# A change to a kernel

A Trainium2 kernel in Tile. Each change is traced through the code before it is run; then its result is given, and at the end why.

## The inputs

From the reference program:

~~~python
D_MODEL = 2048
BATCH = 1
SEQ = 256
DEPTH = 1
D_CONV = 1024
CONV_K = 3
N_HEADS = 16
N_KV_HEADS = 4
HEAD_DIM = 64
D_ATTN = N_HEADS * HEAD_DIM
D_KV = N_KV_HEADS * HEAD_DIM
D_MIX = D_CONV + D_ATTN
D_IN = 3 * D_CONV + D_ATTN + 2 * D_KV
WINDOW = 128
ATTN_BLOCK = 128
N_GROUPS = 4
EXPERTS_PER_GROUP = 8
N_EXPERTS = N_GROUPS * EXPERTS_PER_GROUP
TOP_K = 2
D_EXPERT = 512
MOE_BLOCK = 256
PLE_DIM = 256
EPS = 1e-6
NEG_INF = -1e30
kernel_name = "hymba_conv_swa_hiermoe_ple"
_drawn_inputs = setup_inputs
def setup_inputs(seed: int = 0) -> dict:
    key = jax.random.key(seed)
    ks = jax.random.split(key, 24)
    f32 = jnp.float32
    def nrm(k, shape, scale):
        return jax.random.normal(k, shape, f32) * scale
    def gain(k, shape):
        return 1.0 + 0.02 * jax.random.normal(k, shape, f32)
    L = DEPTH
    return {
        "x": nrm(ks[0], (BATCH, SEQ, D_MODEL), 1.0),
        "p": nrm(ks[1], (DEPTH, BATCH, SEQ, PLE_DIM), 1.0),
        "norm_mix": gain(ks[2], (L, D_MODEL)),
        "w_in": nrm(ks[3], (L, D_MODEL, D_IN), D_MODEL ** -0.5),
        "conv_w": nrm(ks[4], (L, CONV_K, D_CONV), CONV_K ** -0.5),
        "q_norm": gain(ks[5], (L, HEAD_DIM)),
        "k_norm": gain(ks[6], (L, HEAD_DIM)),
        "sinks": nrm(ks[7], (L, N_HEADS), 0.5),
        "out_norm_conv": gain(ks[8], (L, D_CONV)),
        "out_norm_attn": gain(ks[9], (L, D_ATTN)),
        "w_out": nrm(ks[10], (L, D_MIX, D_MODEL), D_MIX ** -0.5),
        "norm_ffn": gain(ks[11], (L, D_MODEL)),
        "w_group": nrm(ks[12], (L, D_MODEL, N_GROUPS), D_MODEL ** -0.5),
        "b_group": nrm(ks[13], (L, N_GROUPS), 0.01),
        "w_router": nrm(ks[14], (L, D_MODEL, N_EXPERTS), D_MODEL ** -0.5),
        "b_router": nrm(ks[15], (L, N_EXPERTS), 0.01),
        "w_gate": nrm(ks[16], (L, N_EXPERTS, D_MODEL, D_EXPERT), D_MODEL ** -0.5),
        "w_up": nrm(ks[17], (L, N_EXPERTS, D_MODEL, D_EXPERT), D_MODEL ** -0.5),
        "w_down": nrm(ks[18], (L, N_EXPERTS, D_EXPERT, D_MODEL), D_EXPERT ** -0.5),
        "norm_ple": gain(ks[19], (L, D_MODEL)),
        "w_ple_gate": nrm(ks[20], (L, D_MODEL, D_MODEL), D_MODEL ** -0.5),
        "w_ple": nrm(ks[21], (L, PLE_DIM, D_MODEL), PLE_DIM ** -0.5),
    }
def setup_inputs(seed=0):
    import zlib
    import numpy as np
    out = dict(_drawn_inputs(seed))
    spreads = {}
    factors = {'q_norm': 8.535,
     'k_norm': 9.678,
     'out_norm_conv': 9.261,
     'b_group': 35.029,
     'b_router': 25.957,
     'norm_ple': 64.0,
     'sinks': 8.0,
     'out_norm_attn': 7.223,
     'norm_ffn': 4.246}
    for name, (base, spread) in spreads.items():
        noise = np.random.default_rng([zlib.crc32(name.encode()), seed]).standard_normal(out[name].shape)
        drawn = base * np.exp(spread * noise) if base else spread * noise
        out[name] = __import__('jax').numpy.asarray(drawn.astype(out[name].dtype))
    for name, factor in factors.items():
        out[name] = (out[name] * factor).astype(out[name].dtype)
    return out
~~~

## The kernel

This version passes the check below. Parts that the changes do not touch are left out, as marked.

~~~python
from contextlib import ExitStack
import concourse.bass as bass
import concourse.tile as tile
from concourse import mybir
from concourse._compat import with_exitstack
F32 = mybir.dt.float32
F32R = mybir.dt.float32r
BF16 = mybir.dt.bfloat16
I32 = mybir.dt.int32
AF = mybir.ActivationFunctionType
OP = mybir.AluOpType
AX = mybir.AxisListType
T, D = 256, 2048
DC, DA = 1024, 1024
NH, NKV, HD = 16, 4, 64
NE, NG, EPG, DE = 32, 4, 8, 512
EPS = 1e-6
BIG = 1e30
CAP = 32
NW = NE // 4
NSLOT = 23
NEG_D = -1e30
@with_exitstack
def kernel_body(ctx: ExitStack, tc: tile.TileContext, I, out):
# ... lines 25 to 30 left out
    C = ctx.enter_context(tc.tile_pool(name="const", bufs=1))
    W = ctx.enter_context(tc.tile_pool(name="work", bufs=2))
    R = ctx.enter_context(tc.tile_pool(name="ring", bufs=NSLOT))
    PS = ctx.enter_context(tc.tile_pool(name="ps", bufs=4, space=bass.MemoryType.PSUM))
    DR = ctx.enter_context(tc.tile_pool(name="dr", bufs=1, space=bass.MemoryType.DRAM))
    spill = DR.tile([2, 128, D], F32, name="spill")
    PA = ctx.enter_context(tc.tile_pool(name="pa", bufs=2, space=bass.MemoryType.PSUM))
    ctx.enter_context(tc.manual_schedule())
    used, KEEP = [0], [0]
    def reserve(n):
        KEEP[0] += n
    def alloc(shape, dt, name):
        used[0] += 1
        if name != "ld":
            KEEP[0] = max(KEEP[0] - 1, 0)
        assert used[0] <= NSLOT, (name, used, KEEP, nxt, loads[nxt[0]][0])
        return R.tile(shape, dt, name=name, tag="ring")
    loads, nxt, arrived = [], [0], {}
    def want(key, shape, src):
        loads.append((key, shape, src))
    def pump():
        while nxt[0] < len(loads) and used[0] < NSLOT - KEEP[0]:
            key, shape, src = loads[nxt[0]]
            t = alloc(shape, F32, "ld")
            for i, part in enumerate(src if isinstance(src, list) else [src]):
                nc.sync.dma_start(t[:, i] if isinstance(src, list) else t, part)
            arrived[key] = t
            nxt[0] += 1
    def free(n=1):
        used[0] -= n
        pump()
    def ps():
        return PS.tile([128, 512], F32, name="pst", tag="ps")
    def pa():
        return PA.tile([128, 2, 512], F32, name="pat", tag="pa")
    def w2(shape, name, dt=F32):
        return W.tile(shape, dt, name=name, tag="w2", bufs=6)
# ... lines 68 to 75 left out
    KORD = [2, 3, 0, 1]
# ... lines 77 to 79 left out
    def want_gu(w):
        for j4 in range(4):
            for nm, wt in (("g", w_gate), ("u", w_up)):
                for e in range(4 * w, 4 * w + 4):
                    want((nm, e, j4), [128, 4, 512],
                         wt[e].rearrange("(p j) f -> p j f", j=16)[:, 4 * j4:4 * j4 + 4, :])
    def want_d(w, c0, n):
        m = 512 // n
        for e in range(4 * w, 4 * w + 4, m):
            want(("d", e, c0), [128, m, 4, n],
                 [w_down[e + i].rearrange("(j p) n -> p j n", p=128)[:, :, c0:c0 + n] for i in range(m)])
    TC = [(0, 512), (512, 512), (1024, 512), (1536, 256), (1792, 256)]
# ... lines 92 to 98 left out
    def want_pg(c0, cn, n0):
        kn = cn // 128
        want(("pg", c0, n0), [128, kn, 2048 // kn],
             w_pg_v[:, c0 // 128:(c0 + cn) // 128, n0:n0 + 2048 // kn])
    for c0, cn in TC:
        kn = cn // 128
        for w in range(NW):
            if w == NW - 1 and (c0, cn) == TC[-1]:
                want_pg(c0, cn, 0)
            want_d(w, c0, cn)
        for n0 in range(0, D, 2048 // kn):
            if n0 or (c0, cn) != TC[-1]:
                want_pg(c0, cn, n0)
# ... lines 112 to 123 left out
    vec = C.tile([128, 128], F32, name="vec")
    vec1 = C.tile([16, 128], F32, name="vec1")
    nc.sync.dma_start(vec1, I["norm_mix"][0].rearrange("(k p) -> k p", p=128))
    pump()
    eps = C.tile([128, 1], F32, name="eps")
    nc.vector.memset(eps, EPS)
    one1 = C.tile([128, 1], F32, name="one1")
    nc.vector.memset(one1, 1.0)
    junk = C.tile([128, 1], F32, name="junk")
    nc.scalar.activation(junk, eps, AF.Sqrt)
    ij = C.tile([128, 128], F32, name="ij")
    nc.gpsimd.iota(ij, pattern=[[1, 128]], base=0, channel_multiplier=-1,
                   allow_small_or_imprecise_dtypes=True)
    ident = C.tile([128, 128], F32, name="ident")
    nc.vector.tensor_scalar(ident, ij, 0.0, None, op0=OP.is_equal)
    nc.gpsimd.dma_start(vec[88:89, 0:64], I["q_norm"])
    nc.gpsimd.dma_start(vec[88:89, 64:128], I["q_norm"])
# ... lines 141 to 147 left out
    sink = C.tile([128, NH], F32, name="sink")
    nc.gpsimd.dma_start(sink, rb(I["sinks"], NH))
    onesbd = C.tile([128, 128], F32, name="onesbd")
# ... lines 151 to 153 left out
    dist = C.tile([128, 384], F32, name="dist")
    nc.gpsimd.iota(dist[:, 0:128], pattern=[[1, 128]], base=0, channel_multiplier=-1,
                   allow_small_or_imprecise_dtypes=True)
    nc.gpsimd.iota(dist[:, 128:384], pattern=[[1, 256]], base=-128, channel_multiplier=-1,
                   allow_small_or_imprecise_dtypes=True)
    nc.gpsimd.affine_select(dist[:, 0:128], dist[:, 0:128], [[-1, 128]], OP.is_ge, NEG_D,
                            base=0, channel_multiplier=1)
# ... lines 161 to 164 left out
    slope = C.tile([128, 2, NH], F32, name="slope")
# ... lines 166 to 168 left out
    bias = C.tile([128, 36], F32, name="bias")
    nc.gpsimd.dma_start(bias[:, 0:NG], rb(I["b_group"], NG))
    nc.gpsimd.dma_start(bias[:, NG:36], rb(I["b_router"], NE))
    gffn = C.tile([128, 16], F32, name="gffn")
    nc.gpsimd.dma_start(gffn, I["norm_ffn"][0].rearrange("(p j) -> p j", j=16))
    wr = C.tile([128, 16, 36], F32, name="wr")
    nc.gpsimd.dma_start(wr[:, :, 0:NG], I["w_group"][0].rearrange("(k p) n -> p k n", p=128))
    nc.gpsimd.dma_start(wr[:, :, NG:36], I["w_router"][0].rearrange("(k p) n -> p k n", p=128))
    nsink = C.tile([128, NH], F32, name="nsink")
# ... lines 178 to 181 left out
    ss4 = C.tile([128, 2, 2], F32, name="ss4")
    rstd = C.tile([128, 4], F32, name="rstd")
# ... lines 184 to 188 left out
    nc.vector.tensor_add(rstd[:, 0:2], ss4[:, :, 0], ss4[:, :, 1])
    nc.scalar.activation(rstd[:, 2:4], rstd[:, 0:2], AF.Sqrt, bias=eps, scale=1.0 / D)
    nc.vector.reciprocal(rstd[:, 0:2], rstd[:, 2:4])
    def x_norm(h):
        hs = slice(512 * h, 512 * h + 512)
        nc.scalar.activation(xn[0][:, hs], xt[0][:, hs], AF.Copy, scale=rstd[:, 0:1])
        nc.vector.tensor_scalar(xn[1][:, hs], xt[1][:, hs], rstd[:, 1:2], None, op0=OP.mult)
    gmx = C.tile([128, 16], F32, name="gmx")
    vT = C.tile([128, 96], F32, name="vT")
# ... lines 198 to 201 left out
    gqk = C.tile([128, 1], F32, name="gqk")
    def vec_cols():
        pv = ps()
        nc.tensor.transpose(pv[:, 0:90], vec[0:90, :], ident[0:90, 0:90])
        nc.vector.tensor_copy(vT[:, 0:90], pv[:, 0:90])
        nc.vector.scalar_tensor_tensor(gqk, vT[:, 88:89], HD ** -0.5, vT[:, 89:90], op0=OP.mult, op1=OP.mult)
        nc.gpsimd.tensor_mul(wr, wr, g_ffn_k[:, :, None].to_broadcast([128, 16, 36]))
    def x_split(k2):
        pt = ps()
        for kk in range(2):
            k = 2 * k2 + kk
            for i in range(2):
                nc.tensor.transpose(pt[:, 256 * kk + 128 * i:256 * kk + 128 * i + 128],
                                    xn[i][:, 128 * k:128 * k + 128], ident)
        for kk in range(2):
            k = 2 * k2 + kk
            src = pt[:, 256 * kk:256 * kk + 256]
            xh, xl = xs[k // 4][:, k % 4, 0:256], xs[k // 4][:, k % 4, 256:512]
            nc.scalar.activation(xh, src, AF.Copy, scale=gmx[:, k:k + 1])
            nc.vector.scalar_tensor_tensor(xl, src, gmx[:, k:k + 1], xh.bitcast(F32),
                                           op0=OP.mult, op1=OP.subtract)
# ... lines 223 to 225 left out
    AHEAD = 3
    def split(i, src, shape):
        t = wsl[i % len(wsl)].rearrange("p (a s b) -> p a s b", a=shape[0], s=2)
        nc.scalar.copy(t[:, :, 0], src)
        nc.vector.tensor_sub(t[:, :, 1], src, t[:, :, 0].bitcast(F32))
        wsp[i] = t
    def prep(i):
        if i >= len(granules):
            return
        kind, a, b, q = granules[i]
        if kind == "in":
            split(i, arrived[a, b][:, 4 * q:4 * q + 4, :], [4, 256])
        else:
            split(i, arrived["wo", a, b][:, 2 * q:2 * q + 2, :], [2, 512])
        if q == 1:
            free()
    def keep_warm(n):
        for _ in range(n):
            nc.tensor.matmul(ps(), ident, wr.rearrange("p k n -> p (k n)")[:, 0:512], start=True, stop=True)
    bgq, deferred = [], []
    def defer(n, fn):
        deferred.append([n, fn])
    def run_deferred():
        for d in deferred:
            d[0] -= 1
        while deferred and deferred[0][0] <= 0:
            deferred.pop(0)[1]()
    def bg():
        while bgq:
            try:
                next(bgq[0])
                return
            except StopIteration:
                bgq.pop(0)
    def drain():
        while bgq:
            bg()
    def halves(pt, dst):
        lo = w2([128, 2, 256], "lo")
        nc.scalar.copy(lo, pt[:, :, 256:512])
        nc.vector.tensor_add(dst, pt[:, :, 0:256], lo)
    def k_norm():
# ... lines 268 to 270 left out
        vec_cols()
        pt = ps()
        nc.tensor.matmul(pt, onesbd, sq, start=True, stop=True)
        yield
        rs = w2([128, 2, 256], "rs")
        nc.scalar.activation(rs, pt.rearrange("p (a b) -> p a b", a=2), AF.Sqrt, bias=eps, scale=1.0 / HD)
        yield
        for b in range(2):
# ... lines 279 to 283 left out
    rq = C.tile([128, 2, NH], F32, name="rq")
    prq = [None]
    def q_sums(u):
# ... lines 287 to 290 left out
        if u == 0:
            prq[0] = ps()
        pv = prq[0][:, 0:32].rearrange("p (t h) -> p t h", t=2)
        for b in range(2):
            for tt in range(2):
                h = 4 * u + 2 * b
                nc.tensor.matmul(pv[:, tt, h:h + 2], sq[:, b, 128 * tt:128 * tt + 128], onesbd[:, 0:128:64],
                                 start=True, stop=True)
        yield
        if u == 3:
            nc.scalar.activation(rq, pv, AF.Sqrt, bias=eps, scale=1.0 / HD)
            nc.vector.reciprocal(rq, rq)
            nc.vector.tensor_mul(rq, rq, slope[:, 1, None, :].to_broadcast([128, 2, NH]))
    def attention():
# ... lines 305 to 309 left out
        def scores(b):
            kb, kh = b // 4, (b // 2) % 2
            sp[b] = [ps(), ps()]
            for s in range(2):
                rows = slice(64 * s, 64 * s + 64)
                kk = (kT if kh == s else kS)[rows, kb, :]
                nc.tensor.matmul(sp[b][s][:, 0:128], qT[rows, b, 0:128], kk[:, 0:128], start=True, stop=True)
                nc.tensor.matmul(sp[b][s][:, 128:384], qT[rows, b, 128:256], kk, start=True, stop=True)
        def softmax(b):
            S = Sb[:, b % 2]
# ... lines 320 to 324 left out
            sm = W.tile([128, 2, 12], F32, name="sm")
# ... lines 326 to 334 left out
        def exps(b):
            S, sm = Sb[:, b % 2], sms[b]
            nm, den, es = sm[:, :, 4:6], sm[:, :, 6:8], sm[:, :, 8:10]
            for s in range(2):
                for n, a, m in ((0, 0, 128), (1, 128, 256)):
                    nc.scalar.activation(S[:, s, a:a + m], S[:, s, a:a + m], AF.Exp, bias=nm[:, s, n:n + 1],
                                         scale=2.0 ** (-(2 * b + s + 1) / 2.0), accum_out=den[:, s, n:n + 1])
            nc.scalar.activation(es, es, AF.Exp)
        def normalize(b):
            S, sm = Sb[:, b % 2], sms.pop(b)
            den, es = sm[:, :, 6:8], sm[:, :, 8:10]
            nc.vector.tensor_add(den, den, es)
            nc.vector.reciprocal(den, den)
            for n, a, m in ((0, 0, 128), (1, 128, 256)):
                nc.gpsimd.tensor_mul(S[:, :, a:a + m], S[:, :, a:a + m],
                                     den[:, :, n:n + 1].to_broadcast([128, 2, m]))
        def transposes(b):
            S = Sb[:, b % 2]
            tp[b] = [ps(), ps()]
            for s in range(2):
                for c3 in range(3):
                    cs = slice(128 * c3, 128 * c3 + 128)
                    nc.tensor.transpose(tp[b][s][:, cs], S[:, s, cs], ident)
        def tcopy(b):
            pT = pTb[(b // 2) % 2]
            nc.scalar.copy(pT[:, 2 * (b % 2), :], tp[b][0][:, 0:384])
            nc.vector.tensor_copy(pT[:, 2 * (b % 2) + 1, :], tp[b][1][:, 0:384])
        def values(g):
            pT = pTb[g % 2]
            py = ps()
            pyv = py.rearrange("p (b t) -> p b t", b=2)
            vs = slice(HD * g, HD * g + HD)
            for i in range(2):
                for s in range(2):
                    rows = slice(64 * s, 64 * s + 64)
                    if i == 0:
                        nc.tensor.matmul(pyv[rows], V[:, 0, vs], pT[:, s:4:2, 0:256], start=True, stop=False)
                    else:
                        nc.tensor.matmul(pyv[rows, :, 128:256], V[:, 1, vs], pT[:, s:4:2, 256:384],
                                         start=False, stop=True)
            return pyv
        for t in range(11):
# ... lines 377 to 381 left out
            if 0 <= t - 1 < 8:
                exps(t - 1)
            pyv = values((t - 3) // 2) if t - 3 >= 0 and t % 2 == 0 else None
            yield
            if 0 <= t - 1 < 8:
                normalize(t - 1)
            if pyv is not None:
                y = w2([128, 2, 256], "y")
                nc.vector.tensor_copy(y, pyv)
# ... lines 391 to 398 left out
    def mixed(kb, y, sacc, gcol, eng):
        sq = w2([128, 2, 256], "sq")
        eng.tensor_mul(sq, y, y)
        eng.tensor_add(sacc, sacc, sq)
        def parts():
            for b in range(2):
                nc.scalar.activation(y[:, b], y[:, b], AF.Copy, scale=gcol((kb + b) % 8))
            m = mx[kb // 4]
            ms = slice(kb % 4, kb % 4 + 2)
            nc.scalar.copy(m[:, ms, 0:256], y)
            nc.gpsimd.tensor_sub(m[:, ms, 256:512], y, m[:, ms, 0:256].bitcast(F32))
        defer(1, parts)
    conv_st = {}
    def evac_in(name, pt):
        if name == "k":
            halves(pt, kT)
            bgq.append(k_norm())
        elif name == "v":
            halves(pt, V)
        elif name[0] == "q":
            u = int(name[1])
            halves(pt, qT[:, 2 * u:2 * u + 2, :])
            bgq.append(q_sums(u))
            if u == 3:
                bgq.append(attention())
        elif name[0] == "c":
            conv_st["c"] = w2([128, 2, 256], "cS")
            halves(pt, conv_st["c"])
        elif name[0] == "h":
            cp = int(name[1])
            hS = w2([128, 2, 256], "hS")
# ... lines 430 to 432 left out
            def taps():
                z = w2([128, 2, 256], "z")
                for b in range(2):
                    cb = 2 * cp + b
                    nc.scalar.activation(z[:, b, :], u[:, b, 2:258], AF.Copy, scale=cw(2, cb))
                for k in (1, 0):
                    for b in range(2):
                        nc.vector.scalar_tensor_tensor(z[:, b, :], u[:, b, k:k + 256], cw(k, 2 * cp + b),
                                                       z[:, b, :], op0=OP.mult, op1=OP.add)
                conv_st["z"] = z
            defer(1, taps)
        else:
            cp = int(name[1])
            if cp % 2 == 0:
# ... lines 447 to 449 left out
            nc.vector.tensor_mul(y, y, conv_st["z"])
            mixed(2 * cp, y, sqc, g_oc, nc.vector if cp == 3 else nc.gpsimd)
    rac = C.tile([128, 2, 2], F32, name="rac")
    lgp = [None, None]
    ssq = C.tile([128, 2, 4], F32, name="ssq")
    def out_norms():
        pt = ps()
        for i, acc_ in enumerate((sqa, sqc)):
            for tt in range(2):
# ... lines 459 to 462 left out
        nc.scalar.activation(rac, pt[:, 0:4].rearrange("p (i t) -> p i t", i=2), AF.Sqrt, bias=eps,
                             scale=1.0 / 1024)
        nc.vector.reciprocal(rac, rac)
        for tt in range(2):
            lgp[tt] = ps()
    def router_chunk(c):
        hT = w2([128, 4, 128], "hT"), w2([128, 4, 128], "hT")
        pts = []
        yield
        for tt in range(2):
            pt = ps()
            pts.append(pt)
            for kk in range(4):
                k = 4 * c + kk
                nc.tensor.transpose(pt[:, 128 * kk:128 * kk + 128], xt[tt][:, 128 * k:128 * k + 128], ident)
        yield
        for tt in range(2):
            (nc.vector.tensor_copy if tt else nc.scalar.copy)(hT[tt].rearrange("p a b -> p (a b)"), pts[tt])
        for tt in range(2):
            scr = w2([128, 512], "scr")
# ... lines 483 to 485 left out
        for tt in range(2):
# ... lines 487 to 489 left out
    def evac_out(c, part, pt):
        cs = slice(512 * c, 512 * c + 512)
        for tt in range(2):
            nc.vector.scalar_tensor_tensor(xt[tt][:, cs], pt[:, tt], rac[:, part, tt:tt + 1], xt[tt][:, cs],
                                           op0=OP.mult, op1=OP.add)
        if part == 1:
            bgq.append(router_chunk(c))
    def products(i, pt):
        ws = wsp.pop(i)
        kind, name, hf, q = granules[i]
        if kind == "in":
            for kk in range(4):
                k = 8 * hf + 4 * q + kk
                xk = xs[k // 4][:, k % 4, :]
                first, last = k == 0, k == 15
                if name == "v":
                    for tt in range(2):
                        tsl = slice(128 * tt, 128 * tt + 128)
                        nc.tensor.matmul(pt[:, tt, :], xk[:, tsl], ws[:, kk].rearrange("p a b -> p (a b)"),
                                         start=first, stop=False)
                        nc.tensor.matmul(pt[:, tt, 0:256], xk[:, 256 + 128 * tt:384 + 128 * tt], ws[:, kk, 0],
                                         start=False, stop=last)
                else:
                    for b in range(2):
                        bs = slice(128 * b, 128 * b + 128)
                        nc.tensor.matmul(pt[:, b, :], ws[:, kk, 0, bs], xk, start=first, stop=False)
                        nc.tensor.matmul(pt[:, b, 0:256], ws[:, kk, 1, bs], xk[:, 0:256],
                                         start=False, stop=last)
            return
        k4 = hf
        for tt in range(2):
            for kk in range(2):
                b = 2 * q + kk
                first = k4 in (0, 2) and b == 0
                last = k4 in (1, 3) and b == 3
                mh = mx[k4][:, b, 128 * tt:128 * tt + 128]
                ml = mx[k4][:, b, 256 + 128 * tt:384 + 128 * tt]
                nc.tensor.matmul(pt[:, tt], mh, ws[:, kk, 0], start=first, stop=False)
                nc.tensor.matmul(pt[:, tt], mh, ws[:, kk, 1], start=False, stop=False)
                nc.tensor.matmul(pt[:, tt], ml, ws[:, kk, 0], start=False, stop=last)
    pv1 = ps()
    nc.tensor.transpose(pv1[:, 0:16], vec1, ident[0:16, 0:16])
    nc.vector.tensor_copy(gmx, pv1[:, 0:16])
    x_norm(0)
# ... lines 534 to 543 left out
    pt = None
    RES = {"q1": 5, "q3": 1, "b1": 1}
    n_in = len(cols) * 4
    for i, (kind, a, b, q) in enumerate(granules):
        if i < n_in:
            start, stop = i % 4 == 0, i % 4 == 3
        else:
            start, stop = (i - n_in) % 4 == 0, (i - n_in) % 4 == 3
        if i == len(granules) - 12:
            reserve(4)
        if start:
            pt = pa()
        products(i, pt)
        if i < 2:
# ... lines 558 to 562 left out
        run_deferred()
        if stop and kind == "in":
            evac_in(a, pt)
            if a in RES:
                reserve(RES[a])
        elif stop:
            evac_out(a, 0 if b in (2, 3) else 1, pt)
        if i == n_in:
            assert not bgq
            bgq.append(out_norms())
            free(6)
        bg()
# ... lines 575 to 577 left out
    rt = C.tile([128, 2, 8], F32, name="rt")
    rs2, gw, m1, m2, w1, w2c = (rt[:, :, i:i + 1] for i in range(6))
    nc.vector.tensor_reduce(rs2, ssq, axis=AX.X, op=OP.add)
    nc.scalar.activation(rs2, rs2, AF.Sqrt, bias=eps, scale=1.0 / D)
    nc.vector.reciprocal(rs2, rs2)
    L = C.tile([128, 2, 36], F32, name="L")
    for tt in range(2):
        nc.vector.scalar_tensor_tensor(L[:, tt], lgp[tt][:, 0:36], rs2[:, tt], bias, op0=OP.mult, op1=OP.add)
    iot = C.tile([128, 32], F32, name="iot")
    nc.gpsimd.iota(iot, pattern=[[1, 32]], base=0, channel_multiplier=0, allow_small_or_imprecise_dtypes=True)
    iob = iot[:, None, :].to_broadcast([128, 2, 32])
    Lg, Le = L[:, :, 0:NG], L[:, :, NG:36]
    gt = C.tile([128, 2, 16], F32, name="gt")
    gm, t1 = rt[:, :, 6:7], rt[:, :, 7:8]
    et = C.tile([128, 5, 2, 32], F32, name="et")
    def first_max(src, n, mcol, tmp, oh):
        nc.vector.tensor_reduce(mcol, src, axis=AX.X, op=OP.max)
        nc.vector.tensor_tensor(tmp, src, mcol.to_broadcast([128, 2, n]), op=OP.is_equal)
        nc.vector.scalar_tensor_tensor(tmp, tmp, -100.0, iob[:, :, 0:n], op0=OP.mult, op1=OP.add)
        nc.vector.tensor_reduce(t1, tmp, axis=AX.X, op=OP.min)
        nc.vector.tensor_tensor(oh, tmp, t1.to_broadcast([128, 2, n]), op=OP.is_equal)
# ... lines 599 to 609 left out
    asg = C.tile([128, 2, 32], BF16, name="asg")
    nc.vector.tensor_add(asg, oh1, oh2)
    tri = C.tile([128, 2, 128], BF16, name="tri")
    nc.vector.tensor_scalar(tri[:, 0], ij, 0.0, None, op0=OP.is_gt)
    nc.vector.memset(tri[:, 1], 1.0)
    keep_warm(6)
    pr_ = ps()
    nc.tensor.matmul(pr_[:, 0:32], tri[:, 0], asg[:, 0], start=True, stop=True)
    pr2 = ps()
    nc.tensor.matmul(pr2[:, 0:32], tri[:, 1], asg[:, 0], start=True, stop=False)
    nc.tensor.matmul(pr2[:, 0:32], tri[:, 0], asg[:, 1], start=False, stop=True)
    nc.vector.tensor_sub(m2, m2, m1)
    nc.scalar.activation(m2, m2, AF.Exp)
# ... lines 623 to 626 left out
    rk = C.tile([128, 2, 32], F32, name="rk")
    for tt, pp in ((0, pr_), (1, pr2)):
# ... lines 629 to 633 left out
    for tt in range(2):
        nc.scalar.dma_start(spill[tt], hmid[tt])
    cnt = C.tile([128, 32], F32, name="cnt")
    cnti = C.tile([1, 40], I32, name="cnti")
    ov = C.tile([128, 2, 32], F32, name="ov")
    def overflow_counts():
        pc = ps()
        for tt in range(2):
            nc.tensor.matmul(pc[:, 0:32], tri[:, 1], asg[:, tt], start=tt == 0, stop=tt == 1)
        nc.vector.tensor_scalar(cnt, pc[:, 0:32], float(CAP), 0.0, op0=OP.subtract, op1=OP.max)
        nc.vector.tensor_copy(cnti[0:1, 0:32], cnt[0:1, :])
        nc.vector.tensor_reduce(cnti[0:1, 32:33], cnti[0:1, 0:32], axis=AX.X, op=OP.max)
        nc.vector.tensor_scalar(ov, rk, float(CAP), None, op0=OP.is_ge)
        nc.vector.tensor_mul(ov, ov, aw)
# ... lines 648 to 651 left out
    def select(w):
        es = slice(4 * w, 4 * w + 4)
        sel[w] = w2([128, 4, 128], "sel")
        for tt in range(2):
            o = sel[w][:, tt].rearrange("p (e s) -> p e s", e=4)
            nc.vector.tensor_tensor(o, iot[:, None, :].to_broadcast([128, 4, 32]),
                                    rk[:, tt, es, None].to_broadcast([128, 4, 32]), op=OP.is_equal)
            nc.gpsimd.tensor_mul(sel[w][:, 2 + tt].rearrange("p (e s) -> p e s", e=4), o,
                                 aw[:, tt, es, None].to_broadcast([128, 4, 32]))
            nc.vector.tensor_scalar(sel[w][:, tt], sel[w][:, tt], rs2[:, tt], None, op0=OP.mult)
        xg[w] = alloc([128, 16, 128], F32, "xg")
    def gather(w, j4):
        pt = ps()
        for jj in range(4):
            j = 4 * j4 + jj
            for tt in range(2):
                nc.tensor.matmul(pt[:, 128 * jj:128 * jj + 128], hmid[tt][:, j::16], sel[w][:, tt],
                                 start=tt == 0, stop=tt == 1)
        nc.vector.tensor_tensor(xg[w][:, 4 * j4:4 * j4 + 4, :], pt.rearrange("p (j s) -> p j s", j=4),
                                gffn[:, 4 * j4:4 * j4 + 4, None].to_broadcast([128, 4, 128]), op=OP.mult)
    def select_t(w):
        pt = ps()
        for tt in range(2):
            nc.tensor.transpose(pt[:, 128 * tt:128 * tt + 128], sel[w][:, 2 + tt], ident)
        nc.scalar.copy(swT(w), pt[:, 0:256])
    def gate_up(w):
        pt = pa()
        g = xg[w]
        if w + 1 < NW:
            reserve(1)
        for j4 in range(4):
            if j4 == 0 and w == NW - 1:
                reserve(6)
            for n, nm in enumerate("gu"):
                for jj in range(4):
                    j = 4 * j4 + jj
                    for e in range(4):
                        wt = arrived[nm, 4 * w + e, j4]
                        nc.tensor.matmul(pt[32 * e:32 * e + 32, n, :], g[:, j, 32 * e:32 * e + 32],
                                         wt[:, jj, :], start=j == 0, stop=j == 15,
                                         tile_position=(0, 32 * e))
                free(4)
                if w == 0 and j4 == 0:
                    gather(0, 2 + n)
            if j4 == 0 and w == 0:
                select_t(0)
            if j4 == 1 and w + 1 < NW:
                select(w + 1)
            if j4 == 2 and w + 1 < NW:
                for jn in range(4):
                    gather(w + 1, jn)
                select_t(w + 1)
        free(1)
        sg = w2([128, 512], "sg")
        nc.scalar.activation(sg, pt[:, 0], AF.Sigmoid)
        hh = w2([128, 512], "hh")
        nc.vector.tensor_mul(hh, pt[:, 0], sg)
        nc.vector.tensor_mul(hh, pt[:, 1], hh)
        p2 = ps()
        for j in range(4):
            nc.tensor.transpose(p2[:, 128 * j:128 * j + 128], hh[:, 128 * j:128 * j + 128], ident)
        nc.scalar.copy(hTw(w), p2)
    ple = [None, None]
    def ple_product():
        ptile = arrived["p"]
        pT = alloc([128, 2, 256], F32, "plT")
        for k in range(2):
            pt = ps()
            for tt in range(2):
                nc.tensor.transpose(pt[:, 128 * tt:128 * tt + 128], ptile[:, tt, 128 * k:128 * k + 128], ident)
            nc.scalar.copy(pT[:, k], pt[:, 0:256])
        for tt in range(2):
            ple[tt] = alloc([128, D], F32, "ple")
        for n in range(4):
            ns = slice(512 * n, 512 * n + 512)
            for tt in range(2):
                pt = ps()
                for k in range(2):
                    nc.tensor.matmul(pt, pT[:, k, 128 * tt:128 * tt + 128], arrived["ple", k][:, ns],
                                     start=k == 0, stop=k == 1)
                nc.scalar.copy(ple[tt][:, ns], pt)
        free(4)
    keep_warm(3)
    select(0)
    gather(0, 0)
    gather(0, 1)
    for w in range(NW):
        gate_up(w)
        if w == 1:
            overflow_counts()
        if w == 4:
            reserve(3)
        if w == 5:
            ple_product()
    acc = hmid
    gs = [alloc([128, D], F32, "gs") for _ in range(2)]
    wsl[:] = [alloc([128, 2048], F32R, f"wsq{i}") for i in range(3)]
    hs = alloc([128, 4, 512], F32R, "hs")
    ss5 = C.tile([128, 2, 5], F32, name="ss5")
    rs5 = C.tile([128, 2, 1], F32, name="rs5")
    def down(ci):
        c0, cn = TC[ci]
        m, last = 512 // cn, ci == len(TC) - 1
        cs = slice(c0, c0 + cn)
        ys = [None] * NW
        po = pa()
        def scatter(w):
            for tt in range(2):
                nc.tensor.matmul(po[:, tt, 0:cn], swT(w)[:, 128 * tt:128 * tt + 128], ys[w],
                                 start=w == 0, stop=w == NW - 1)
        for w in range(NW):
            pt = ps()
            hv = hTw(w).rearrange("p (j s) -> p j s", j=4)
            if w == NW - 1 and last:
                drain()
                wsl.append(alloc([128, 2048], F32R, "wsq"))
                prep_pg(ci, 0)
                prep_pg(ci, 1)
                keep_warm(4)
            for eg in ((0, 1), (2, 3)) if m == 2 else (range(4),):
                for j in range(4):
                    for e in eg:
                        d = arrived["d", 4 * w + e - e % m, c0][:, e % m, j, :]
                        nc.tensor.matmul(pt[32 * e:32 * e + 32, 0:cn], hv[:, j, 32 * e:32 * e + 32], d,
                                         start=j == 0, stop=j == 3, tile_position=(0, 32 * e))
            free(4 // m)
            if w:
                scatter(w - 1)
            ys[w] = w2([128, cn], "y")
            nc.scalar.copy(ys[w], pt[:, 0:cn])
            bg()
            if w == 4 and last:
                nc.scalar.activation(junk, eps, AF.Sqrt)
        scatter(NW - 1)
        for i in range(4 if last else 1):
            if not bgq:
                prep_pg(ci, i)
        for tt in range(2):
            nc.vector.tensor_add(acc[tt][:, cs], po[:, tt, 0:cn], acc[tt][:, cs])
    def pg_steps(ci):
        return [(n, q) for n in range(4) for q in range(TC[ci][1] // 256)]
    def prep_pg(ci, i):
        c0, cn = TC[ci]
        kn, nu = cn // 128, 2048 * 128 // cn
        steps = pg_steps(ci)
        if i < len(steps) and i not in wsp:
            n, q = steps[i]
            n0 = 512 * n // nu * nu
            split(i, arrived["pg", c0, n0][:, 2 * q:2 * q + 2, 512 * n - n0:512 * n - n0 + 512], [2, 512])
            if 512 * n + 512 == n0 + nu and q == kn // 2 - 1:
                free()
    def gate_product(ci):
        c0, cn = TC[ci]
        cs, kn, k0 = slice(c0, c0 + cn), cn // 128, c0 // 128
        last = ci == len(TC) - 1
        fin = []
        def finish(n, tt, sg):
            ns = slice(512 * n, 512 * n + 512)
            if n == 3:
                nc.vector.tensor_mul(sg, sg, ple[tt][:, ns])
            nc.vector.tensor_add(sg, sg, acc[tt][:, ns])
            nc.sync.dma_start(out[128 * tt:128 * tt + 128, ns], sg)
        for tt in range(2):
            pt2 = ps()
            for kk in range(kn):
                nc.tensor.transpose(pt2[:, 128 * kk:128 * kk + 128],
                                    acc[tt][:, c0 + 128 * kk:c0 + 128 * kk + 128], ident)
            tm = w2([128, 4, 128], "tm")
            nc.vector.tensor_tensor(tm[:, 0:kn], pt2.rearrange("p (k t) -> p k t", k=4)[:, 0:kn],
                                    g_ple[:, k0:k0 + kn, None].to_broadcast([128, kn, 128]), op=OP.mult)
            hh = hs[:, 0:kn, 128 * tt:128 * tt + 128]
            nc.scalar.copy(hh, tm[:, 0:kn])
            nc.vector.tensor_sub(hs[:, 0:kn, 256 + 128 * tt:384 + 128 * tt], tm[:, 0:kn], hh.bitcast(F32))
        steps = pg_steps(ci)
        prep_pg(ci, 0)
        for tt in range(2):
            scr = w2([128, 512], "scr")
            nc.scalar.activation(scr[:, 0:cn], acc[tt][:, cs], AF.Square, accum_out=ss5[:, tt, ci:ci + 1])
        if last:
            nc.vector.tensor_reduce(rs5, ss5, axis=AX.X, op=OP.add)
            nc.scalar.activation(rs5, rs5, AF.Sqrt, bias=eps, scale=1.0 / D)
            nc.vector.reciprocal(rs5, rs5)
        for i, (n, q) in enumerate(steps):
            if not last:
                prep_pg(ci, i + 1)
            if q == 0:
                pt = pa()
            ws = wsp.pop(i)
            for kk in range(2):
                b = 2 * q + kk
                for tt in range(2):
                    mh = hs[:, b, 128 * tt:128 * tt + 128]
                    ml = hs[:, b, 256 + 128 * tt:384 + 128 * tt]
                    nc.tensor.matmul(pt[:, tt], mh, ws[:, kk, 0], start=b == 0, stop=False)
                    nc.tensor.matmul(pt[:, tt], mh, ws[:, kk, 1], start=False, stop=False)
                    nc.tensor.matmul(pt[:, tt], ml, ws[:, kk, 0], start=False, stop=b == kn - 1)
            ns = slice(512 * n, 512 * n + 512)
            if q == kn // 2 - 1:
                for tt in range(2):
                    if ci == 0:
                        nc.scalar.copy(gs[tt][:, ns], pt[:, tt])
                    else:
                        nc.vector.tensor_add(gs[tt][:, ns], pt[:, tt], gs[tt][:, ns])
                    if last:
                        sg = w2([128, 512], "sg")
                        nc.scalar.activation(sg, gs[tt][:, ns], AF.Sigmoid, scale=rs5[:, tt])
                        if n < 3:
                            nc.gpsimd.tensor_mul(sg, sg, ple[tt][:, ns])
                        fin.append((n, tt, sg))
                    if len(fin) > 2:
                        finish(*fin.pop(0))
            yield
        for f in fin:
            finish(*f)
    for ci in range(len(TC)):
        down(ci)
        drain()
        bgq.append(gate_product(ci))
    drain()
    def overflow():
        ring = lambda shape, name: R.tile(shape, F32, name=name, tag="ring")
        xf = [ring([128, 8, 256], f"xf{i}") for i in range(2)]
        hm = [ring([128, D], f"hm{i}") for i in range(2)]
        ecur = C.tile([128, 1], F32, name="ecur")
        ohe = C.tile([128, 32], F32, name="ohe")
        wc = C.tile([128, 2], F32, name="wc")
        nc.vector.memset(ecur, 0.0)
        for tt in range(2):
            nc.sync.dma_start(hm[tt], spill[tt])
            nc.vector.tensor_scalar(hm[tt], hm[tt], rs2[:, tt], None, op0=OP.mult)
            for j4 in range(4):
                pt = ps()
                for jj in range(4):
                    nc.tensor.transpose(pt[:, 128 * jj:128 * jj + 128], hm[tt][:, 4 * j4 + jj::16], ident)
                nc.vector.tensor_tensor(xf[j4 // 2][:, 4 * (j4 % 2):4 * (j4 % 2) + 4, 128 * tt:128 * tt + 128],
                                        pt.rearrange("p (j s) -> p j s", j=4),
                                        gffn[:, 4 * j4:4 * j4 + 4, None].to_broadcast([128, 4, 128]), op=OP.mult)
        def expert(e):
            pts = [pa(), pa()]
            for j4 in range(4):
                for n, wt in enumerate((w_gate, w_up)):
                    t = ring([128, 4, 512], "wl")
                    src = wt[bass.ds(e, 1)].rearrange("o (p j) f -> (o p) j f", j=16)
                    nc.sync.dma_start(t, src[:, 4 * j4:4 * j4 + 4, :])
                    for jj in range(4):
                        j = 4 * j4 + jj
                        for tt in range(2):
                            nc.tensor.matmul(pts[tt][:, n], xf[j // 8][:, j % 8, 128 * tt:128 * tt + 128],
                                             t[:, jj], start=j == 0, stop=j == 15)
            hT = [w2([128, 4, 128], "oT") for _ in range(2)]
            for tt in range(2):
                nc.vector.tensor_scalar(ohe, iot, ecur, None, op0=OP.is_equal)
                nc.vector.tensor_mul(ohe, ohe, ov[:, tt])
                nc.vector.tensor_reduce(wc[:, tt:tt + 1], ohe, axis=AX.X, op=OP.add)
                hh = w2([128, 512], "hh")
                nc.scalar.activation(hh, pts[tt][:, 0], AF.Sigmoid)
                nc.vector.tensor_mul(hh, pts[tt][:, 0], hh)
                nc.vector.tensor_mul(hh, pts[tt][:, 1], hh)
                pt = ps()
                for j in range(4):
                    nc.tensor.transpose(pt[:, 128 * j:128 * j + 128], hh[:, 128 * j:128 * j + 128], ident)
                nc.scalar.copy(hT[tt].rearrange("p a b -> p (a b)"), pt)
            for c in range(4):
                cs = slice(512 * c, 512 * c + 512)
                t = ring([128, 4, 512], "wl")
                src = w_down[bass.ds(e, 1)].rearrange("o (j p) n -> p (o j) n", p=128)
                nc.sync.dma_start(t, src[:, :, cs])
                for tt in range(2):
                    pt = ps()
                    for j in range(4):
                        nc.tensor.matmul(pt, hT[tt][:, j], t[:, j], start=j == 0, stop=j == 3)
                    nc.vector.scalar_tensor_tensor(acc[tt][:, cs], pt, wc[:, tt:tt + 1], acc[tt][:, cs],
                                                   op0=OP.mult, op1=OP.add)
        with tc.For_i(0, NE, 1) as e:
            more = nc.values_load(cnti[0:1, bass.ds(e, 1)], min_val=0, max_val=T,
                                  skip_runtime_bounds_check_because="a count of at most 256 tokens")
            with tc.If(more > 0):
                expert(e)
            nc.vector.tensor_scalar(ecur, ecur, 1.0, None, op0=OP.add)
        aT = [ring([128, 8, 256], f"aT{i}") for i in range(2)]
        for tt in range(2):
            for c in range(4):
                scr = w2([128, 512], "scr")
                nc.scalar.activation(scr, acc[tt][:, 512 * c:512 * c + 512], AF.Square,
                                     accum_out=ss5[:, tt, c:c + 1])
                pt = ps()
                for kk in range(4):
                    k = 4 * c + kk
                    nc.tensor.transpose(pt[:, 128 * kk:128 * kk + 128], acc[tt][:, 128 * k:128 * k + 128], ident)
                nc.vector.tensor_tensor(aT[c // 2][:, 4 * (c % 2):4 * (c % 2) + 4, 128 * tt:128 * tt + 128],
                                        pt.rearrange("p (k t) -> p k t", k=4),
                                        g_ple[:, 4 * c:4 * c + 4, None].to_broadcast([128, 4, 128]), op=OP.mult)
        nc.vector.tensor_reduce(rs5, ss5[:, :, 0:4], axis=AX.X, op=OP.add)
        nc.scalar.activation(rs5, rs5, AF.Sqrt, bias=eps, scale=1.0 / D)
        nc.vector.reciprocal(rs5, rs5)
        for n in range(4):
            ns = slice(512 * n, 512 * n + 512)
            pt = pa()
            for c in range(4):
                t = ring([128, 4, 512], "wl")
                nc.sync.dma_start(t, w_pg_v[:, 4 * c:4 * c + 4, ns])
                for kk in range(4):
                    k = 4 * c + kk
                    for tt in range(2):
                        nc.tensor.matmul(pt[:, tt], aT[k // 8][:, k % 8, 128 * tt:128 * tt + 128], t[:, kk],
                                         start=k == 0, stop=k == 15)
            for tt in range(2):
                sg = w2([128, 512], "sg")
                nc.scalar.activation(sg, pt[:, tt], AF.Sigmoid, scale=rs5[:, tt])
                nc.vector.tensor_mul(sg, sg, ple[tt][:, ns])
                nc.vector.tensor_add(sg, sg, acc[tt][:, ns])
                nc.sync.dma_start(out[128 * tt:128 * tt + 128, ns], sg)
    any_more = nc.values_load(cnti[0:1, 32:33], min_val=0, max_val=T,
                              skip_runtime_bounds_check_because="a count of at most 256 tokens")
    with tc.If(any_more > 0):
        overflow()
_INS = ['x', 'p', 'norm_mix', 'w_in', 'conv_w', 'q_norm', 'k_norm', 'sinks', 'out_norm_conv',
        'out_norm_attn', 'w_out', 'norm_ffn', 'w_group', 'b_group', 'w_router', 'b_router',
        'w_gate', 'w_up', 'w_down', 'norm_ple', 'w_ple_gate', 'w_ple']
_OUTS = [((1, T, D), 'float32')]
def kernel(**inputs):
    import numpy as _np
    import concourse.bacc as _bacc
    from concourse.bass_utils import run_bass_kernel_spmd as _run
    nc = _bacc.Bacc("TRN2", target_bir_lowering=False, num_devices=1)
    arrays, aps = {}, {}
    for name in _INS:
        a = _np.ascontiguousarray(inputs[name])
        arrays[f"in_{name}_dram"] = a
        aps[name] = nc.dram_tensor(f"in_{name}_dram", a.shape, mybir.dt.from_np(a.dtype),
                                   kind="ExternalInput").ap()
    shape, dtype = _OUTS[0]
    o = nc.dram_tensor("out_0_dram", shape, mybir.dt.from_np(_np.dtype(dtype)), kind="ExternalOutput").ap()
# ... lines 985 to 989 left out
~~~

## The check

Each version is built for the chip and then run in the instruction-level simulator with its race detector on. The run must end, and the outputs must be finite and agree with the reference within bounds. A version can fail by a data race, a semaphore race, a deadlock, NaN or inf, wrong values, a read of memory that it has not written, or a refusal by the build. The simulator fills memory that was never written with NaN and refuses most reads of bytes that still belong to an earlier tile. Tile gives a tile its slot at its first write; tiles of one tag take their slots in the order in which the code first writes them, while other ready work may be reordered; a deadlock over slots is found when the kernel is built.

## Change 1, to the kernel above

~~~diff
--- before.py
+++ after.py
@@ -749,6 +749,7 @@
     hs = alloc([128, 4, 512], F32R, "hs")
     ss5 = C.tile([128, 2, 5], F32, name="ss5")
     rs5 = C.tile([128, 2, 1], F32, name="rs5")
+    early = {}
     def down(ci):
         c0, cn = TC[ci]
         m, last = 512 // cn, ci == len(TC) - 1
@@ -767,7 +768,12 @@
                 wsl.append(alloc([128, 2048], F32R, "wsq"))
                 prep_pg(ci, 0)
                 prep_pg(ci, 1)
-                keep_warm(4)
+                early[1] = [pa()[:, tt] for tt in range(2)]
+                early[2] = [ps(), ps()]
+                for n in (1, 2):
+                    for tt in range(2):
+                        nc.tensor.matmul(early[n][tt], ident, gs[tt][:, 512 * n:512 * n + 512],
+                                         start=True, stop=False)
             for eg in ((0, 1), (2, 3)) if m == 2 else (range(4),):
                 for j in range(4):
                     for e in eg:
@@ -783,11 +789,10 @@
             if w == 4 and last:
                 nc.scalar.activation(junk, eps, AF.Sqrt)
         scatter(NW - 1)
-        for i in range(4 if last else 1):
-            if not bgq:
-                prep_pg(ci, i)
         for tt in range(2):
             nc.vector.tensor_add(acc[tt][:, cs], po[:, tt, 0:cn], acc[tt][:, cs])
+        if not bgq:
+            prep_pg(ci, 0)
     def pg_steps(ci):
         return [(n, q) for n in range(4) for q in range(TC[ci][1] // 256)]
     def prep_pg(ci, i):
@@ -823,7 +828,8 @@
             nc.scalar.copy(hh, tm[:, 0:kn])
             nc.vector.tensor_sub(hs[:, 0:kn, 256 + 128 * tt:384 + 128 * tt], tm[:, 0:kn], hh.bitcast(F32))
         steps = pg_steps(ci)
-        prep_pg(ci, 0)
+        for i in range(4 if last else 1):
+            prep_pg(ci, i)
         for tt in range(2):
             scr = w2([128, 512], "scr")
             nc.scalar.activation(scr[:, 0:cn], acc[tt][:, cs], AF.Square, accum_out=ss5[:, tt, ci:ci + 1])
@@ -834,27 +840,29 @@
         for i, (n, q) in enumerate(steps):
             if not last:
                 prep_pg(ci, i + 1)
+            ready = last and n in early
             if q == 0:
-                pt = pa()
+                pt = early[n] if ready else pa()
+                pt = pt if ready else [pt[:, 0], pt[:, 1]]
             ws = wsp.pop(i)
-            for kk in range(2):
-                b = 2 * q + kk
-                for tt in range(2):
+            for tt in range(2):
+                for kk in range(2):
+                    b = 2 * q + kk
                     mh = hs[:, b, 128 * tt:128 * tt + 128]
                     ml = hs[:, b, 256 + 128 * tt:384 + 128 * tt]
-                    nc.tensor.matmul(pt[:, tt], mh, ws[:, kk, 0], start=b == 0, stop=False)
-                    nc.tensor.matmul(pt[:, tt], mh, ws[:, kk, 1], start=False, stop=False)
-                    nc.tensor.matmul(pt[:, tt], ml, ws[:, kk, 0], start=False, stop=b == kn - 1)
+                    nc.tensor.matmul(pt[tt], mh, ws[:, kk, 0], start=b == 0 and not ready, stop=False)
+                    nc.tensor.matmul(pt[tt], mh, ws[:, kk, 1], start=False, stop=False)
+                    nc.tensor.matmul(pt[tt], ml, ws[:, kk, 0], start=False, stop=b == kn - 1)
             ns = slice(512 * n, 512 * n + 512)
             if q == kn // 2 - 1:
                 for tt in range(2):
                     if ci == 0:
-                        nc.scalar.copy(gs[tt][:, ns], pt[:, tt])
-                    else:
-                        nc.vector.tensor_add(gs[tt][:, ns], pt[:, tt], gs[tt][:, ns])
+                        nc.scalar.copy(gs[tt][:, ns], pt[tt])
+                    elif not ready:
+                        nc.vector.tensor_add(gs[tt][:, ns], pt[tt], gs[tt][:, ns])
                     if last:
                         sg = w2([128, 512], "sg")
-                        nc.scalar.activation(sg, gs[tt][:, ns], AF.Sigmoid, scale=rs5[:, tt])
+                        nc.scalar.activation(sg, pt[tt] if ready else gs[tt][:, ns], AF.Sigmoid, scale=rs5[:, tt])
                         if n < 3:
                             nc.gpsimd.tensor_mul(sg, sg, ple[tt][:, ns])
                         fin.append((n, tt, sg))
~~~

### Trace

1. The diff, hunk by hunk.
 - `early = {}`: a Python dict, no device memory.
 - In `down`, at `w == NW - 1 and last`: `keep_warm(4)` goes. `early[1]` is built from `pa()` (tag "pa", bufs=2, two banks per tile) and `early[2]` from two `ps()` (tag "ps", bufs=4, one bank per tile). Four matmuls write `ident` times `gs` columns into them.
 - End of `down`: the prep loop of up to four steps becomes one `prep_pg(ci, 0)`, placed after the adds into `acc`.
 - `gate_product` opening: preps 0..3 when last, otherwise 0.
 - The product loop: `pt` becomes a list of two views, tt and kk swap nesting, ready groups start without `start=True`, and sigmoid reads PSUM for ready n.

2. New operands. `gs[tt][:, 512*n:...]` is a [128, 512] F32 SBUF moving operand, `ident` is [128, 128] F32, and the output is 512 fp32 columns, which is one 2 KiB bank. ScalarE reading `pt[tt]` from PSUM is legal. Who writes gs for n = 1, 2? ci = 0 copies every n, and ci = 1..3 add to it. `drain()` stands just above the new lines, so gate_product(3) is traced in full before the read. The bytes are written under that name.

3. Accumulation bits. Does `start=False` on the later products add onto the identity product? In each bank the identity matmul is the first, with start=True, over all 128 partitions and 512 columns, so the bits of the bank are set. The products follow with `start=b == 0 and not ready`, that is False. Each tt has its own bank. The Trainium skill's PSUM page states that a matmul without the first flag adds where the bit is set, so the sum is gs + product. Swapping tt and kk in the non-ready case leaves start at b == 0 and stop at b == kn-1 per bank. That holds.

4. The prep moves. For ci = 4, cn = 256, so kn = 2, nu = 1024, and the steps are (0,0), (1,0), (2,0), (3,0). `wsl` holds four tiles after the append, so preps 0..3 use separate tiles. Preps 0 and 1 run in `down`; the later calls skip them by `i not in wsp`. Prep 1 frees the n0 = 0 granule and prep 3 frees n0 = 1024. Does moving preps 2 and 3 later starve a load? The load list ends for `down` with the w = 7 d tiles and then pg n0 = 1024; prep 1's free, w = 7's `free(2)` and the earlier frees come before, so no load awaits preps 2 and 3. For ci < 4, `prep_pg(ci, 0)` runs when bgq is empty, and again harmlessly in `gate_product`.

5. The ps slots. At w = 7, `pt = ps()` is called before the two early tiles but first written after them. First-write order is early[2][0], early[2][1], pt(7). Live then: pt(6) at most until its ScalarE copy, two early tiles, and pt(7), giving four of four. In `gate_product` the two pt2 transposes turn over the other two slots, since pt(7) is released by its copy. The early pair is released after the n = 2 sigmoids. No block there.

6. The pa slots. The line is `early[1] = [pa()[:, tt] for tt in range(2)]`. A list comprehension evaluates its expression on each trip: tt = 0 calls `pa()` and takes view [:, 0]; tt = 1 calls `pa()` again and takes view [:, 1] of another tile. Each call runs `PA.tile([128, 2, 512], ...)`. So early[1] stands on two pa tiles, not on the two halves of one. The pool has bufs=2.

7. What is live on tag "pa" at that point? `po = pa()` of down(4) is first written by scatter(0), traced at w = 1. By w = 7, scatters 0..5 have been traced. scatter(6) comes after the w = 7 expert matmuls and scatter(7) after the loop. po's last reads are the two `tensor_add(acc, po, acc)` lines, which follow scatter(7). So po keeps slot 0 until then. The last pt of gate_product(3) was released by its VectorE adds into gs, so slot 1 is free for early[1][0].

8. The four new matmuls in order:
 - n = 1, tt = 0: early[1][0] takes slot 1.
 - n = 1, tt = 1: early[1][1] needs a third pa slot. Slot 0 is po's, slot 1 is early[1][0]'s.
 - early[1][0] is released only after its sigmoid in gate_product(4), and po only after scatter(6), scatter(7) and the adds.
 All of those need TensorE matmuls that stand later in the code. The Trainium skill's TensorE page states that matmuls start and complete in program order, with only weight loads pulled ahead. A TensorE stream in the code's order therefore waits at the second early matmul for a release that lies behind it on the same queue.

9. Could reordering in the scheduler dissolve the cycle? The kernel enters `tc.manual_schedule()`, whose printed use points to the written order; its exact freedom is not shown. Suppose scatter(6) and scatter(7) did move ahead, so that early[1][1] got po's slot. Then n = 0 calls `pa()` for `pt`, and both slots hold early[1] tiles. They are released only by the n = 1 sigmoids, which depend on n = 1 products written after the n = 0 products on TensorE. The same shape of block arises again, so two further inversions would be needed. The cycle is over slots, which the build detects.

10. The remaining reads. With `ready`, `sg` scales gs + product by rs5, which matches the old path where the add precedes the sigmoid. `finish` is unchanged. The overflow branch's pa and ps come after all of this. Nothing else fails earlier: the new code reaches no unwritten memory before the block.

11. Weighing. Values, operands, ps slots and ring order hold. The pa demand is three live tiles for two slots: po, early[1][0] and early[1][1], with po's release behind the blocked matmul on TensorE. The forecast is a deadlock over the "pa" slots, found when the kernel is built. The doubt left is how far scheduling may move TensorE work, and step 9 shows a second block after the first.

Verdict before the run: it deadlocks (chance of passing: 4 in 100).

### Result

The version deadlocked.

~~~text
DeadlockException: Deadlock detected!
Tile pat_6676 (needed by I-6680, InstMatmult from kernel.py::775) is waiting for a slot of tag 'pa' of pool 'pa' (bufs=2); all of that tag's slots are held by pat_6408, pat_6675.
If the tiles on a line above must be live at the same time, raise bufs= for their tag or give some of them another tag.
  line 993, in kernel: with tile.TileContext(nc) as tc:
~~~

## Trying a fix

Steps 6 to 8 found this fault. Tile pat_6676 is the second `pa()` of the comprehension, needed by I-6680, the identity matmul of line 775; pat_6675 is the first, and pat_6408 fits `po`. The repair is to build `early[1]` on one tile, whose two banks suffice.

~~~diff
--- before.py
+++ after.py
@@ -769,5 +769,6 @@
                 prep_pg(ci, 0)
                 prep_pg(ci, 1)
-                early[1] = [pa()[:, tt] for tt in range(2)]
+                pe = pa()
+                early[1] = [pe[:, tt] for tt in range(2)]
                 early[2] = [ps(), ps()]
                 for n in (1, 2):
~~~

One early tile plus `po` fills the two pa slots. `po` goes free at the adds into `acc`, before `pa()` for n = 0; that tile goes free at its adds into `gs`, before n = 3. The ps tag peaks at four. Each early half keeps its own bank, so the start flags hold. The remaining risk is a fault in the mixed F32 and F32R sums that the deadlock hid, which looks small. Chance of passing: 89 in 100.

The patched version passed the check.

The run confirms that the deadlock is gone and that no second fault stood behind it in the check; the patched version was not run on a chip. The patch cures the fault. It adds no wait and gives up no part of the change: both groups, n = 1 and n = 2, still start early. The two `ps()` calls of `early[2]` need no mending: each tile there is the one bank that a half needs, and the ps tag has a slot for each of the four tiles live at its peak.

## Why change 1 failed

Tiles of one tag that must be live together may not outnumber its slots. The rule comes from `bufs=2` and the message. Before the change, `down` held one "pa" tile, `po`, and `gate_product` one `pt` at a time, so their interleaving filled the two slots at most. At this point `drain()` had already ended the other generator, and `keep_warm(4)` used only `ps()`.

On a chip. The build stops while the instructions are being ordered, so no program exists and nothing reaches a chip.

The trace in hindsight. The forecast was right, and steps 6 to 8 decided it.

Step 4's finding that no load waits on preps 2 and 3 holds: for `TC[-1]` the code calls `want_pg(c0, cn, 0)` before the w = 7 `want_d`, so only n0 = 1024 follows those d tiles.

Step 9 supposed a freedom of the scheduler that is not printed; the result settles that the block was not dissolved. The further block it describes, with both early tiles held when n = 0 calls `pa()`, was not run. The patched version holds one early "pa" tile, so it lacks that block. Its pass also bears out, as far as the check goes, what steps 3 and 5 found for the accumulation bits and the ps slots.

To carry over. When a change keeps tiles of a pool live across other work, count the pool calls actually made, a call inside a comprehension once per trip, and add the tiles of that tag already live there before comparing with `bufs`.
